# A change to a kernel

A Trainium2 kernel in Tile for eight cores. Each change is traced through the code before it is run; then its result is given, and at the end why.

## The inputs

From the reference program:

~~~python
D_MODEL = 1024
BATCH = 1
SEQ = 512
DEPTH = 2
N_ATT_HEADS = 8
HEAD_DIM = 64
ATT_W = N_ATT_HEADS * HEAD_DIM
N_IDX_HEADS = 4
IDX_DIM = HEAD_DIM
INDEX_TOPK_MAX = 256
Q_BLOCK = 128
D_SSM = D_MODEL
SSM_HEAD_DIM = 64
N_SSM_HEADS = D_SSM // SSM_HEAD_DIM
N_GROUPS = 2
D_STATE = 128
CONV_K = 4
CHUNK = 128
CONV_CH = D_SSM + 2 * N_GROUPS * D_STATE
ROPE_THETA = 10000.0
EPS = 1e-6
NEG = -1e30
IN_SIZES = (ATT_W, HEAD_DIM, HEAD_DIM, ATT_W,
            N_IDX_HEADS * IDX_DIM, IDX_DIM, N_IDX_HEADS,
            D_SSM, CONV_CH, N_SSM_HEADS,
            D_MODEL, D_MODEL)
N_IN = sum(IN_SIZES)
kernel_name = 'hybrid_dsa_ssd_gated_merge_adaln'
_drawn_inputs = setup_float32
def setup_float32(seed: int = 0) -> dict:
    key = jax.random.key(0)
    ks = jax.random.split(key, 16)
    f32 = jnp.float32
    x = jax.random.normal(ks[0], (BATCH, SEQ, D_MODEL), f32)
    c = jax.random.normal(ks[1], (BATCH, D_MODEL), f32)
    w_ada = jax.random.normal(ks[2], (DEPTH, D_MODEL, 3 * D_MODEL), f32) * (0.5 * D_MODEL ** -0.5)
    b_ada = jax.random.normal(ks[3], (DEPTH, 3 * D_MODEL), f32) * 0.02
    norm_g = 1.0 + 0.05 * jax.random.normal(ks[4], (DEPTH, D_MODEL), f32)
    w_in = jax.random.normal(ks[5], (DEPTH, D_MODEL, N_IN), f32) * D_MODEL ** -0.5
    conv_w = jax.random.normal(ks[6], (DEPTH, CONV_K, CONV_CH), f32) * CONV_K ** -0.5
    conv_b = jax.random.normal(ks[7], (DEPTH, CONV_CH), f32) * 0.02
    dt0 = jnp.exp(jax.random.uniform(ks[8], (DEPTH, N_SSM_HEADS), f32, math.log(1e-3), math.log(1e-1)))
    dt_bias = dt0 + jnp.log(-jnp.expm1(-dt0))
    a_log = jnp.log(jax.random.uniform(ks[9], (DEPTH, N_SSM_HEADS), f32, 1.0, 16.0))
    d_skip = 1.0 + 0.1 * jax.random.normal(ks[10], (DEPTH, N_SSM_HEADS), f32)
    ssm_norm_g = 1.0 + 0.05 * jax.random.normal(ks[11], (DEPTH, D_SSM), f32)
    w_branch_a = jax.random.normal(ks[12], (DEPTH, ATT_W, D_MODEL), f32) * ATT_W ** -0.5
    w_branch_s = jax.random.normal(ks[13], (DEPTH, D_SSM, D_MODEL), f32) * D_SSM ** -0.5
    w_out = jax.random.normal(ks[14], (DEPTH, D_MODEL, D_MODEL), f32) * D_MODEL ** -0.5
    final_g = 1.0 + 0.05 * jax.random.normal(ks[15], (D_MODEL,), f32)
    return {'x': x, 'c': c, 'w_ada': w_ada, 'b_ada': b_ada, 'norm_g': norm_g, 'w_in': w_in,
            'conv_w': conv_w, 'conv_b': conv_b, 'dt_bias': dt_bias, 'a_log': a_log, 'd_skip': d_skip,
            'ssm_norm_g': ssm_norm_g, 'w_branch_a': w_branch_a, 'w_branch_s': w_branch_s,
            'w_out': w_out, 'final_g': final_g}
def setup_float32(seed=0):
    import zlib
    import numpy as np
    out = dict(_drawn_inputs(seed))
    spreads = {}
    factors = {'b_ada': 2.943, 'norm_g': 3.164, 'conv_b': 8.0, 'd_skip': 3.542, 'ssm_norm_g': 4.864}
    for name, (base, spread) in spreads.items():
        noise = np.random.default_rng([zlib.crc32(name.encode()), seed]).standard_normal(out[name].shape)
        drawn = base * np.exp(spread * noise) if base else spread * noise
        out[name] = __import__('jax').numpy.asarray(drawn.astype(out[name].dtype))
    for name, factor in factors.items():
        out[name] = (out[name] * factor).astype(out[name].dtype)
    return out
def setup_inputs():
    return {k: jnp.asarray(v).astype(jnp.bfloat16) for k, v in setup_float32(0).items()}
~~~

## The kernel

This version passes the check below. Parts that the changes do not touch are left out, as marked.

~~~python
import numpy as np
import ml_dtypes
from concourse import mybir, bass
A = mybir.AluOpType
F = mybir.ActivationFunctionType
AX = mybir.AxisListType
BF = mybir.dt.bfloat16
F32 = mybir.dt.float32
F32R = mybir.dt.float32r
G8 = [list(range(8))]
def input_shard_spec():
    s = ("core_a", "core_b", "hbm")
    return {"x": (None, s, None), "w_ada": (None, None, s)}
def _tables():
    L, hd = 512, 64
    inv = 10000.0 ** (-np.arange(0, hd, 2, dtype=np.float32) / hd)
    ang = np.arange(L, dtype=np.float32)[:, None] * inv.astype(np.float32)[None, :]
    ang = np.concatenate([ang, ang], -1)
    cos, sin = np.cos(ang), np.sin(ang)
    sgn = np.concatenate([-np.ones(32), np.ones(32)]).astype(np.float32)
    rope = np.stack([cos, sin * sgn[None]], 1).astype(np.float32)
    ropeT = np.stack([cos.T, (sin * sgn[None]).T], 1)
# ... lines 23 to 31 left out
def kernel(tc, ins, outs):
    nc = tc.nc
    V, S, T, P, SY = nc.vector, nc.scalar, nc.tensor, nc.gpsimd, nc.sync
# ... lines 35 to 46 left out
    with ExitStack() as es:
# ... lines 48 to 50 left out
        pc = es.enter_context(tc.psum_pool(name="pc", bufs=4))
        pss = es.enter_context(tc.psum_pool(name="ps", bufs=4))
        es.enter_context(tc.manual_schedule(engines={mybir.EngineType.SP, mybir.EngineType.PE, mybir.EngineType.DVE, mybir.EngineType.Activation, mybir.EngineType.Pool}))
        def cps(name):
            return pc.tile([128, 512], F32, name=name, tag="c")
        def sps(name):
            return pss.tile([128, 512], F32, name=name, tag="s")
        def exchange(stream, *items):
            with tc.collective(replica_groups=G8, shared_outs=[d for d, *_ in items], sems=len(items), stream=stream) as cc:
                for i, (d, s_, kind, pat) in enumerate(items):
                    cc.remote_dma_broadcast_einops(d, s_, remote_sem=cc.sems[i], **{kind: pat})
                for i, (d, *_) in enumerate(items):
                    cc.wait_inc(cc.sems[i], 16, acquire=[d])
        AG = ("repeat", "R p f -> S p R f")
        A2A = ("rearrange", "R p (S f) -> S p R f")
        def load(dst, src, step):
            for k in range(0, dst.shape[1], step):
                SY.dma_start(out=dst[:, k:k + step], in_=src[:, k:k + step])
        def kp(src):
            return src.rearrange("(k p) n -> p k n", p=128)
        stg = cp.tile([72, 128], BF, name="stg")
        stb = cp.tile([48, 128], BF, name="stb")
        brow = cp.tile([1, 2, 3, 128], BF, name="brow")
        cst = cp.tile([128, 5, 128], BF, name="cst")
        warm = cp.tile([1, 8], F32, name="warm")
# ... lines 76 to 78 left out
        S.dma_start(out=cst[:, 0], in_=cst_d[:, 0, :])
        wada = [wp.tile([128, 8, 384], BF, name=f"wada{l}", tag="wo1", bufs=1) for l in range(2)]
        load(wada[0], kp(ins["w_ada"][0]), 4)
        xr = ap.tile([64, 1024], BF, name="xr", tag="fc", bufs=5)
        S.dma_start(out=xr[:], in_=ins["x"][0])
        identf_t = cp.tile([128, 128], F32, name="identf")
        S.dma_start(out=stg[8:24, :], in_=ins["norm_g"].rearrange("l (k p) -> (l k) p", p=128))
        S.dma_start(out=stg[24:72, :], in_=ins["b_ada"].rearrange("l (k p) -> (l k) p", p=128))
        S.dma_start(out=identf_t[:], in_=idf_d[:, :])
        S.dma_start(out=cst[:, 1:5], in_=cst_d[:, 1:5, :])
        grp = pid // 4
        offs = [pid * 128, 1024 + grp * 128, 1280 + grp * 128]
        hp = cp.tile([128, 3, 2, 2], BF, name="hp")
        rope = cp.tile([64, 2, 64], F32, name="rope")
        causal = cp.tile([128, 256], F32, name="causal")
        ropeT = cp.tile([64, 2, 512], F32, name="ropeT")
        W = [{}, {}]
        def load_loc(l, halves=(0, 1)):
            w = W[l]
            wl = kp(w_in[l])
            if 0 in halves:
                w["loc"] = wp.tile([128, 8, 468], BF, name="wloc", tag="wloc", bufs=1)
            for kh in halves:
                ks = slice(kh * 4, kh * 4 + 4)
                for c0, c1, o in ((0, 324, 1152), (324, 452, 512), (452, 468, 4036)):
                    SY.dma_start(out=w["loc"][:, ks, c0:c1], in_=wl[:, ks, o:o + c1 - c0])
        def load_bc(l):
            W[l]["bc"] = wp.tile([128, 8, 512], BF, name="wbc", tag="wbc", bufs=1)
            load(W[l]["bc"], kp(w_in[l])[:, :, 3524:4036], 4)
        def load_col(l, a, b):
            if a == 0:
                W[l]["col"] = wp.tile([128, 8, 640], BF, name="wcol", tag="wcol", bufs=1)
            for c0, o, n in [(0, 2500 + pid * 128, 128), (128, 1476 + pid * 128, 128), (256, pid * 64, 64), (320, 640 + pid * 64, 64),
                             (384, 4052 + pid * 128, 128), (512, 5076 + pid * 128, 128)][a:b]:
                load(W[l]["col"][:, :, c0:c0 + n], kp(w_in[l])[:, :, bass.ds(o, n)], 8 if l == 0 else 4)
        gscr = cp.tile([1, 8], F32, name="gscr")
        gscb = cp.tile([1, 8], BF, name="gscb")
        def gate_on(apx):
            SY.dma_start(out=gscr[0:1, 0:1] if apx.dtype == F32 else gscb[0:1, 0:2], in_=apx)
        def load_out(l, nm):
# ... lines 119 to 121 left out
            if nm == "o":
                ts = [ap.tile([128, 4, 1024], BF, name="wo0", tag="hall1"), wp.tile([128, 4, 1024], BF, name="wo1", tag="wo1", bufs=1)]
            else:
                ts = [wp.tile([128, nk, 1024], BF, name="w" + nm, tag="w" + nm, bufs=1)]
# ... lines 126 to 134 left out
        identf = identf_t[:]
        identb = cst[:, 0, :]
        u1b, t2b, negdup = cst[:, 1, :], cst[:, 2, :], cst[:, 3, :]
        onesf_t = cp.tile([128, 128], F32, name="onesf")
        P.memset(onesf_t[:], 1.0)
        onesf = onesf_t[:]
        maskz = cp.tile([128, 2, 256], BF, name="maskz")
        P.memset(maskz[:], 0.0)
        wz = maskz[:].rearrange("p a b -> p (a b)")
        zrow = cp.tile([1, 128], BF, name="zrow")
        V.memset(zrow[:], 0.0)
        onesb = cp.tile([1, 512], BF, name="onesb")
        V.memset(onesb[:], 1.0)
        def trans(dst_ps, src, ident):
            T.transpose(dst_ps, src, ident)
        pT = pc.tile([128, 128], BF, name="pT", tag="c")
        trans(pT[:, 0:8], stg[0:8, :], identb[0:8, 0:8])
        cT = cp.tile([128, 8], F32, name="cT")
        V.tensor_copy(cT[:], pT[:, 0:8])
        th = cp.tile([128, 8], F32, name="th")
        S.activation(th[:], cT[:], F.Tanh, scale=0.5)
        sc = cp.tile([128, 8], F32, name="sc")
        sqr = ap.tile([64, 1024], BF, name="sqr", tag="fc", bufs=5)
        ssq0 = cp.tile([64, 1], F32, name="ssq0")
# ... lines 159 to 161 left out
        schl = cp.tile([128, 8, 2], BF, name="schl")
        V.tensor_copy(schl[:, :, 0], sc[:])
        V.tensor_tensor(schl[:, :, 1], sc[:], schl[:, :, 0], A.subtract)
        xT_ps = pc.tile([128, 8, 64], BF, name="xT_ps", tag="c")
        for k in range(8):
            trans(xT_ps[:, k], xr[:, k * 128:(k + 1) * 128], identb[0:64, 0:64])
        xT = ap.tile([128, 8, 64], F32, name="xT", tag="xT", bufs=2)
        V.tensor_copy(xT[:], xT_ps[:])
        prB = cp.tile([128, 48], F32, name="prB")
        hpf = cp.tile([128, 3, 2, 2], F32, name="hpf")
        Dc = cp.tile([128, 2], F32, name="Dc")
        browh = cp.tile([1, 2, 3, 128], BF, name="browh")
        mhalf = cp.tile([128, 1], F32, name="mhalf")
        V.memset(mhalf[:], -0.5)
        def rs_bcast(ms_of, n, width, name):
            ms = ap.tile([64, width], F32, name=name + "ms", tag="ms")
            V.tensor_scalar(ms[:], ms_of, 1.0 / n, 1e-6, A.mult, A.add)
            rs = ap.tile([64, width], F32, name=name + "rs", tag="rs")
            P.tensor_tensor(rs[:], ms[:], mhalf[0:64, :].to_broadcast([64, width]), A.pow)
            return rs
        def bcast_rows(rs, width, name, mk=cps):
            rb = mk(name + "rb")
            for j in range(width):
                T.matmul(rb[:, j * 64:(j + 1) * 64], lhsT=rs[:, j:j + 1].to_broadcast([64, 128]), rhs=identf[0:64, 0:64], start=True, stop=True)
            return rb
        def warmup(n):
            wps = cps("wps")
            for _ in range(n):
                T.matmul(wps[:], lhsT=wz[:, 0:128], rhs=wz[:], start=True, stop=True)
        moda = []
        def small_loads():
            for i in range(3):
                SY.dma_start(out=stb[24 + i * 8:32 + i * 8, :], in_=conv_w.rearrange("l t c -> (l t) c")[:, bass.ds(offs[i], 128)])
                SY.dma_start(out=brow[0:1, :, i, :], in_=conv_b[:, bass.ds(offs[i], 128)].unsqueeze(0))
            for i, n in enumerate(("dt_bias", "a_log", "d_skip")):
                SY.dma_start(out=hp[:, i], in_=ins[n][:, bass.ds(pid * 2, 2)].unsqueeze(0).to_broadcast([128, 2, 2]))
            SY.dma_start(out=stb[0:16, :], in_=ins["ssm_norm_g"].rearrange("l (k p) -> (l k) p", p=128))
            SY.dma_start(out=stb[16:24, :], in_=ins["final_g"].rearrange("(k p) -> k p", p=128))
        def modulation(l):
            mps = pss.tile([128, 6], F32, name="mps", tag="s")
            for m in range(3):
                for k in range(8):
                    T.matmul(mps[:, m * 2:m * 2 + 2], lhsT=wada[l][:, k, m * 128:(m + 1) * 128], rhs=schl[:, k, :], start=(k == 0), stop=(k == 7))
            modl = cp.tile([128, 3], F32, name=f"modl{l}")
            V.tensor_reduce(modl[:], mps[:].rearrange("p (a b) -> p a b", b=2), axis=AX.X, op=A.add)
            if l == 0:
                gate_on(modl[0:1, 0:1])
            ma = cp.tile([128, 8, 3], F32, name=f"moda{l}")
            exchange("m", (ma[:], modl[:], *AG))
            moda.append(ma)
# ... lines 212 to 214 left out
        prT_ps = pc.tile([128, 72], BF, name="prT_ps", tag="c")
        trans(prT_ps[:], stg[:], identb[0:72, 0:72])
        prT = cp.tile([128, 72], F32, name="prT")
# ... lines 218 to 220 left out
        xh = ap.tile([128, 8, 64], F32, name="xh", tag="fc", bufs=5)
# ... lines 222 to 225 left out
        for hf in range(2):
# ... lines 227 to 229 left out
        mod = cp.tile([128, 2, 24], F32, name="mod")
        A1 = cp.tile([128, 2, 8], F32, name="A1")
        gate = cp.tile([128, 2, 8], F32, name="gate")
        def mod_finish(l):
            V.tensor_tensor(mod[:, l].rearrange("p (r m) -> p r m", m=3), moda[l][:],
                            prT[:, 24 + 24 * l:48 + 24 * l].rearrange("p (r m) -> p r m", m=3), A.add)
            V.scalar_tensor_tensor(A1[:, l], mod[:, l, 8:16], 1.0, prT[:, 8 + 8 * l:16 + 8 * l], A.add, A.mult)
            V.tensor_scalar(gate[:, l], mod[:, l, 16:24], 0.5, None, A.mult)
        def late_params():
            ps_ = pc.tile([128, 48], BF, name="prB_ps", tag="c")
            trans(ps_[:], stb[:], identb[0:48, 0:48])
            V.tensor_copy(hpf[:], hp[:])
            S.activation(hpf[:, 1], hpf[:, 1], F.Exp)
            V.tensor_copy(Dc[0:64, :], hpf[0:64, 2, :, 0])
            V.tensor_copy(Dc[64:128, :], hpf[64:128, 2, :, 1])
            V.tensor_scalar(browh[:], brow[:], 0.5, None, A.mult)
            V.tensor_scalar(hpf[:, 1], hpf[:, 1], -1.0, None, A.mult)
            prps.append(ps_)
        prps = []
        def late_params2():
            V.tensor_copy(prB[:, 0:24], prps[0][:, 0:24])
            V.tensor_scalar(prB[:, 24:48], prps[0][:, 24:48], 0.5, None, A.mult)
        def bc(apx):
            return apx.unsqueeze(2).to_broadcast([128, apx.shape[1], 64])
        def rowsum(dst, sq, ks):
            for k in ks:
                T.matmul(dst, lhsT=sq[:, k], rhs=onesf[:, 0:1] if sq.dtype == F32 else t2b[:, 127:128], start=(k == ks[0]), stop=(k == ks[-1]))
        def split_hl(src, dst):
            V.tensor_copy(dst[:, 0], src)
            V.tensor_tensor(dst[:, 1], src, dst[:, 0], A.subtract)
        def projT(ps_of, wt, cs, ks, rhs, np_, first=0, last=None):
            last = last or (lambda c, k: k == ks[-1])
            for c in cs:
                for k in ks:
                    T.matmul(ps_of(c), lhsT=wt(k, c * 128), rhs=rhs[:, 0:np_, k, :], start=(k == first), stop=last(c, k))
        dgs = {}
        def build_dg(l, i):
            dg = ap.tile([128, 4, 128], F32R if l == 0 else BF, name="dg", tag="dg", bufs=3)
            col = 24 + i * 8 + l * 4
            for t in range(4):
                if l == 0 and i != 2:
                    S.activation(dg[:, t], identf, F.Copy, scale=prB[:, col + t:col + t + 1])
                else:
                    P.tensor_scalar(dg[:, t], identf, prB[:, col + t:col + t + 1], None, A.mult)
            dgs[i] = dg
        xsum = [None]
        xdz = []
        TK = [[9, 4, 6, 1, 2, 1, 1, 1, 1], [3, 3, 7, 1, 3, 1, 1, 1, 1]]
        rs0 = None
        for l in range(2):
            hp_prec = l == 0
            AD = F32 if hp_prec else BF
            SD = F32R if hp_prec else BF
            npass = 2 if hp_prec else 1
            PW = 64 * npass
            w = W[l]
            h = ap.tile([128, 8, 64], F32, name="h", tag="fc", bufs=5)
            hl = ap.tile([128, 2, 8, 64], BF, name="hl", tag="hl")
            hli = ap.tile([128, 8, 2, 64], BF, name="hli", tag="fs", bufs=4)
# ... lines 289 to 295 left out
            else:
                rs1 = rs_bcast(xsum[0], 1024, 1, "n1")
                xh = ap.tile([128, 8, 64], F32, name="xh", tag="fc", bufs=5)
                V.tensor_tensor(xh[:], xT[:], bc(A1[:, l]), A.mult)
                warmup(3)
                rb = bcast_rows(rs1, 1, "n1")
                rbs = ap.tile([128, 64], F32, name="rbs", tag="rd")
                S.activation(rbs[:], rb[:, 0:64], F.Copy)
# ... lines 304 to 310 left out
            hall = [ap.tile([128, 8, 8, 64], BF, name=f"hall{i}", tag=f"hall{i}") for i in range(npass)]
# ... lines 312 to 315 left out
            xz = ap.tile([128, 4, 2, 128], SD, name="xdz", tag="xdz")
            P.memset(xz[:].bitcast(F32) if l == 0 else xz[:], 0.0)
            xdz.append(xz)
            if l == 1:
                warmup(7)
            loc = cps("loc")
            for k in range(8):
                T.matmul(loc[:, 0:468], lhsT=hli[:, k].rearrange("p i f -> p (i f)"), rhs=w["loc"][:, k], start=(k == 0), stop=(k == 7))
            bcp = sps("bcp")
            def bcproj(cs):
                projT(lambda c: bcp[:, c * PW:(c + 1) * PW], lambda k, c0: w["bc"][:, k, c0:c0 + 128], cs, range(8), hl, npass)
            ll = ap.tile([64, 468], F32, name="ll", tag="fs", bufs=4)
# ... lines 328 to 332 left out
            def rope_rows(dst, src, nh, tag):
                s3 = src.rearrange("p (h d) -> p h d", d=64)
                B = ap.tile([64, nh, 64], F32, name="ropeB", tag=tag)
                V.tensor_tensor(dst, s3, rope[:, 0:1, :].to_broadcast([64, nh, 64]), A.mult)
                V.tensor_tensor(B[:, :, 0:32], s3[:, :, 32:64], rope[:, 1:2, 0:32].to_broadcast([64, nh, 32]), A.mult)
                V.tensor_tensor(B[:, :, 32:64], s3[:, :, 0:32], rope[:, 1:2, 32:64].to_broadcast([64, nh, 32]), A.mult)
                V.tensor_tensor(dst, dst, B[:], A.add)
            qk = ap.tile([64, 6, 64], F32, name="qk", tag="qk")
# ... lines 341 to 347 left out
            trans(tp[:, 128:192], qk[:, 2:4].rearrange("p a b -> p (a b)"), identf[0:64, 0:64])
            def cmm(pp, i, ps):
                for k in range(8):
                    T.matmul(pp[:], lhsT=w["col"][:, k, i * 128:(i + 1) * 128], rhs=hall[ps][:, :, k, :], start=(k == 0 and ps == 0), stop=(k == 7 and ps == npass - 1))
            def cproj(i, pp):
                for ps in range(npass):
                    cmm(pp, i, ps)
                return pp
# ... lines 356 to 359 left out
            wi = ap.tile([128, 4], F32, name="wi", tag="wi")
            dtl = ap.tile([128, 16], F32, name="dtl", tag="dtl")
            kvs = ap.tile([128, 128], AD, name="kvs", tag="kvs")
# ... lines 363 to 369 left out
            kr = ap.tile([64, 2, 64], F32, name="kr", tag="kr")
            kiT = ap.tile([128, 64], F32, name="kiT", tag="kiT")
# ... lines 372 to 374 left out
            qiT = ap.tile([128, 2, 64], F32, name="qiT", tag="qiT")
            V.tensor_copy(qiT[:].rearrange("p a b -> p (a b)"), tp[:, 64:192])
            kia = ap.tile([128, 8, 64], F32, name="kia", tag="kia")
            dta = ap.tile([128, 8, 2], F32, name="dta", tag="dta")
# ... lines 379 to 386 left out
            kva = ap.tile([128, 8, 128], AD, name="kva", tag="kva")
# ... lines 388 to 390 left out
            bcl = ap.tile([128, 256], AD, name="bcl", tag="bcl")
            bca = ap.tile([128, 8, 256], AD, name="bca", tag="big")
# ... lines 393 to 401 left out
            def convin(i, src):
                xp = ap.tile([128, 515], SD, name=f"xp{i}", tag="xp", bufs=2)
                V.memset(xp[:, 0:3].bitcast(F32) if hp_prec else xp[:, 0:3], 0.0)
                S.activation(xp[:, 3:515] if i == 0 else xp[:, 3:515].rearrange("p (r f) -> p r f", f=64), src, F.Copy)
                return xp
            def conv(i, xp, odt):
                dg = dgs[i]
                cv = sps(f"cv{i}")
                for t in range(4):
                    T.matmul(cv[:], lhsT=dg[:, t], rhs=xp[:, t:t + 512], start=(t == 0), stop=False)
                T.matmul(cv[:], lhsT=browh[0:1, l, i], rhs=onesb[0:1, :], start=False, stop=True)
                tt = ap.tile([128, 512], F32, name="tt", tag="fs", bufs=4)
                S.activation(tt[:], cv[:], F.Tanh)
                o = ap.tile([128, 512], odt, name=f"cvo{i}", tag=f"cvo{i}")
                V.scalar_tensor_tensor(o[:], tt[:], 1.0, cv[:], A.add, A.mult)
                return o
# ... lines 418 to 428 left out
            for b in range(2):
                r = ap.tile([128, 2, 256], F32, name="relu", tag="relu", bufs=2)
# ... lines 431 to 437 left out
            for hh in (0, 2, 1, 3):
                ns = ap.tile([128, 256], F32, name="score", tag="score", bufs=2)
# ... lines 440 to 457 left out
            ml = ap.tile([128, 128], F32, name="ml", tag="ml")
            tk = [score, 0]
            def topk(n):
                for _ in range(n):
                    i = tk[1] // 2
                    if tk[1] >= 31:
                        return
                    if tk[1] % 2 == 0:
                        V.max(ml[:, i * 8:i * 8 + 8], tk[0][:])
                    else:
                        nx = ap.tile([128, 256], F32, name="work", tag="work", bufs=2)
                        V.match_replace(nx[:], ml[:, i * 8:i * 8 + 8], tk[0][:], -3e38)
                        tk[0] = nx
                    tk[1] += 1
            tks = iter(TK[l])
            def topseg():
                topk(next(tks))
            dx = ap.tile([128, 4, 2], F32, name="dx", tag="dx")
# ... lines 476 to 478 left out
            da = ap.tile([128, 4, 2], F32, name="da", tag="da")
# ... lines 480 to 482 left out
            dw = ap.tile([128, 4, 2], F32, name="dw", tag="dw")
            V.tensor_scalar(dw[:], da[:], 2.0, None, A.add)
            V.reciprocal(dw[:], dw[:])
            dy = ap.tile([128, 4, 2], F32, name="dy", tag="dy")
            V.scalar_tensor_tensor(dy[:], da[:], 2.0, dw[:], A.mult, A.mult)
            for _ in range(2):
                ey = ap.tile([128, 4, 2], F32, name="ey", tag="ey")
# ... lines 490 to 498 left out
            dt = ap.tile([128, 4, 2], F32, name="dt", tag="dt")
            V.scalar_tensor_tensor(dt[:], dx[:], 0.0, dy[:], A.max, A.add)
            adt = ap.tile([128, 4, 2], F32, name="adt", tag="adt")
            topk(1)
            V.tensor_tensor(adt[:], dt[:], hpf[:, 1, l].unsqueeze(1).to_broadcast([128, 4, 2]), A.mult)
            ahl = ap.tile([128, 2, 4, 2], BF, name="ahl", tag="ahl")
# ... lines 505 to 513 left out
            qs = ap.tile([128, 512], BF, name="qs", tag="qs")
            tga = ap.tile([64, 512], F32, name="tga", tag="fs", bufs=4)
            S.activation(tga[:], qp[64:128, :], F.Tanh, scale=0.5)
            gsr = ap.tile([64, 512], AD, name="gsr", tag="mr", bufs=4)
            V.scalar_tensor_tensor(gsr[:], tga[:], 1.0, qp[64:128, :], A.add, A.mult)
            rot = ap.tile([64, 512], F32, name="rot", tag="fs", bufs=4)
            for hf in range(2):
                S.activation(rot[hf * 32:hf * 32 + 32, :], qp[32 - hf * 32:64 - hf * 32, :], F.Copy)
            q1 = ap.tile([64, 512], F32, name="q1", tag="fs", bufs=4)
            S.activation(q1[:], qp[0:64, :], F.Copy)
            nacs = ap.tile([128, 4, 2], F32, name="nacs", tag="nacs")
            V.tensor_scalar(nacs[:].rearrange("p c h -> p (c h)"), nap[:, 0:8], -1.0, None, A.mult)
            cd = ap.tile([128, 4, 2], F32, name="cd", tag="cd")
# ... lines 527 to 530 left out
            qall = ap.tile([128, 8, 64], BF, name="qall", tag="qall")
            gar = ap.tile([64, 8, 64], AD, name="gar", tag="gar")
# ... lines 533 to 535 left out
            E = []
            for hh in range(2):
                sg = cps("sg")
                e = ap.tile([128, 4, 128], F32, name="E", tag="ex", bufs=4)
# ... lines 540 to 565 left out
            btp = pss.tile([128, 512], F32 if hp_prec else BF, name="btp", tag="s")
# ... lines 567 to 576 left out
            tt = ap.tile([128, 512], F32, name="tt", tag="fs", bufs=4)
            zc = ap.tile([128, 512], F32, name="zc", tag="fs", bufs=4)
            S.activation(tt[:], zp[:], F.Tanh, scale=0.5)
            S.activation(zc[:], zp[:], F.Copy)
            cbs = ap.tile([128, 512], F32, name="cbs", tag="fs", bufs=4)
            S.activation(cbs[:], cb[:], F.Copy)
            bk = ap.tile([128, 3, 128], BF, name="bk", tag="bk")
            S.activation(bk[:].rearrange("p c n -> p (c n)"), btp[:, 0:384], F.Copy)
            X = ap.tile([128, 512], F32, name="X", tag="ex", bufs=4)
            S.activation(X[:], ac[:], F.Exp)
            S.activation(tt[:], tt[:], F.Copy, bias=1.0)
            M = []
            for hh in range(2):
                m = ap.tile([128, 4, 128], SD, name="M", tag="mr", bufs=4)
# ... lines 591 to 593 left out
            sz = ap.tile([128, 512], F32, name="sz", tag="sz")
            P.tensor_tensor(sz[:], tt[:], zc[:], A.mult)
            xd2 = ap.tile([128, 4, 128], BF, name="xd2", tag="xd2")
# ... lines 597 to 600 left out
            for hh in range(2):
                xv = xdz[l][:, :, hh, hh * 64:hh * 64 + 64]
                V.tensor_tensor(xd2[:, :, hh * 64:hh * 64 + 64], xv, E[hh][:, :, 127:128].to_broadcast([128, 4, 64]), A.mult)
            topseg()
            stp = sps("stp")
            for c in range(3):
                T.matmul(stp[:, c * 128:c * 128 + 128], lhsT=bk[:, c], rhs=xd2[:, c], start=True, stop=True)
            yp = sps("yp")
            for c in range(4):
# ... lines 610 to 612 left out
            pv = None
            prev = []
            for c in range(3):
                pn = ap.tile([128, 128], SD, name="pv", tag="pv", bufs=3)
# ... lines 617 to 629 left out
            y1 = ap.tile([128, 512], F32, name="y1", tag="fs", bufs=4)
            V.scalar_tensor_tensor(y1[:], xs[:], Dc[:, l:l + 1], yp[:], A.mult, A.add)
            topseg()
            yx = ap.tile([128, 384], F32, name="yx", tag="fs", bufs=4)
# ... lines 634 to 637 left out
            y2 = ap.tile([128, 512], F32, name="y2", tag="y2")
            V.scalar_tensor_tensor(y2[:], y1[:], 0.5, sz[:], A.mult, A.mult)
            yg = ap.tile([128, 8, 64], F32, name="yg", tag="yg")
            exchange("y", (yg[:], y2[:], *A2A))
            topk(31)
            mlB = ap.tile([64, 128], F32, name="mlB", tag="mlB")
            V.tensor_copy(mlB[:], ml[64:128, ::-1])
            V.tensor_tensor(mlB[:], mlB[:], ml[0:64, :], A.max)
            Tm = ap.tile([64, 1], F32, name="Tm", tag="Tm")
            V.tensor_reduce(Tm[:], mlB[:], axis=AX.X, op=A.min)
            Td = ap.tile([128, 1], F32, name="Td", tag="Td")
# ... lines 649 to 652 left out
            glt = {}
            def glproj(i):
                gp = sps(f"gp{i}")
                cproj(3 + i, gp)
                glt[i] = (ap.tile([128, 512], AD, name=f"tg{i}", tag="mr", bufs=4), gp)
            def gltanh(i):
                S.activation(glt[i][0][:], glt[i][1][:], F.Tanh, scale=0.5)
            if l == 1:
                glproj(1)
                gltanh(1)
                glproj(0)
                gltanh(0)
            lgs = []
            for g in range(4):
                lg = cps(f"lg{g}")
                for i in range(npass):
                    T.matmul(lg[:], lhsT=qall[:, 2 * g:2 * g + 2, :].rearrange("p a b -> p (a b)"), rhs=kall[i], start=(i == 0), stop=False)
                lgs.append(lg)
            ysq = ap.tile([128, 8, 64], AD, name="ysq", tag="fs", bufs=4)
            def ysum():
                yss = sps("yss")
                S.activation(ysq[:], yg[:], F.Square)
                for g in range(2):
                    rowsum(yss[0:64, g:g + 1], ysq, range(g * 4, g * 4 + 4))
                return yss
            if l == 1:
                yss = ysum()
            else:
                glproj(1)
                gltanh(1)
            for g in range(4):
                T.matmul(lgs[g][:], lhsT=negdup, rhs=maskz[:].rearrange("p a b -> p (a b)"), start=False, stop=True)
            if l == 0:
                glproj(0)
            vv = ap.tile([128, 4, 64], AD, name="vv", tag="vv")
            sga = ap.tile([128, 4, 64], AD, name="sga", tag="sga")
# ... lines 689 to 691 left out
            yn = ap.tile([128, 8, 64], F32, name="yn", tag="fs", bufs=4)
            P.tensor_tensor(yn[:], yg[:], bc(prB[:, 8 * l:8 + 8 * l]), A.mult)
            pr, mxs, sms = [], [], []
            def softmax1(g):
                mx = ap.tile([128, 1], F32, name="mx", tag="mx", bufs=2)
                V.reduce_max(mx[:], lgs[g][:], axis=AX.X)
                V.tensor_scalar(mx[:], mx[:], -0.125, None, A.mult)
                p = ap.tile([128, 512], AD, name="p", tag="ex", bufs=4)
                sm = ap.tile([128, 1], F32, name="sm", tag="sm", bufs=2)
                S.activation(p[:], lgs[g][:], F.Exp, bias=mx[:], scale=0.125, accum_out=sm[:])
                pr.append(p)
                sms.append(sm)
            def softmax2(g):
                rc = ap.tile([128, 1], F32, name="rc", tag="rc", bufs=2)
                V.reciprocal(rc[:], sms[g][:])
                V.tensor_scalar(pr[g][:], pr[g][:], rc[:], None, A.mult)
            if l == 1:
                yrs = rs_bcast(yss[0:64, 0:2], 512, 2, f"y{l}")
            softmax1(0)
            softmax1(1)
            softmax2(0)
            softmax1(2)
            softmax2(1)
            softmax1(3)
            softmax2(2)
            softmax2(3)
            if l == 0:
                yss = ysum()
                yrs = rs_bcast(yss[0:64, 0:2], 512, 2, f"y{l}")
            gts = ap.tile([128, 2, 8, 64], AD, name="gts", tag="big")
            if l == 0:
                gltanh(0)
            exchange("g", (gts[:, 1], glt[1][0][:], *A2A))
            m2 = ap.tile([128, 512], F32, name="m2", tag="y2")
            def yspart(hf):
                ysp = sps("ysp")
                projT(lambda c: ysp[:, (c - hf * 4) * PW:(c - hf * 4 + 1) * PW], w["s"], range(hf * 4, hf * 4 + 4), range(8), ynhl, npass)
                pv4 = ysp[:, 0:4 * PW].rearrange("p (c i f) -> p c i f", i=npass, f=64)
                src = pv4[:, :, 0]
                if npass == 2:
                    t_ = ap.tile([128, 4, 64], F32, name="gtmp", tag="fs", bufs=4)
                    S.activation(t_[:], pv4[:, :, 0], F.Copy)
                    V.tensor_tensor(t_[:], t_[:], pv4[:, :, 1], A.add)
                    src = t_[:]
                V.scalar_tensor_tensor(m2[:, hf * 256:hf * 256 + 256].rearrange("p (c f) -> p c f", f=64), gts[:, 1, hf * 4:hf * 4 + 4], 1.0, src, A.add, A.mult)
            og = ap.tile([128, 4, 64], F32, name="og", tag="og")
            oghl = ap.tile([128, 2, 4, 64], BF, name="oghl", tag="oghl")
            op = pss.tile([64, 512], F32, name="op", tag="s")
            pts = []
            def ptrans(g):
                ptp = pc.tile([128, 512], AD, name="ptp", tag="c")
                for t in range(4):
                    trans(ptp[:, t * 128:(t + 1) * 128], pr[g][:, t * 128:(t + 1) * 128], idl)
                pt = ap.tile([128, 512], AD, name="pt", tag="mr", bufs=4)
                if g % 2:
                    V.tensor_copy(pt[:], ptp[:])
                else:
                    S.activation(pt[:], ptp[:], F.Copy)
                pts.append(pt)
            def pvmul(g):
                gl = slice(g * 128, g * 128 + 128)
                for t in range(4):
                    T.matmul(op[:, gl], lhsT=vv[:, t], rhs=pts[g][:, t * 128:(t + 1) * 128], start=(t == 0), stop=(t == 3))
            def ogate(gs):
                for e in range(2):
                    es_ = slice(e * 64, e * 64 + 64)
                    V.scalar_tensor_tensor(og[es_, gs], op[:].rearrange("p (g e f) -> p g e f", e=2, f=64)[:, gs, e], 0.5, sga[es_, gs], A.mult, A.mult)
                V.tensor_copy(oghl[:, 0, gs], og[:, gs])
                if npass == 2:
                    V.tensor_tensor(oghl[:, 1, gs], og[:, gs], oghl[:, 0, gs], A.subtract)
            ptrans(0)
            ptrans(1)
            yb = bcast_rows(yrs, 2, f"y{l}", sps)
            ybs = ap.tile([128, 128], F32, name="ybs", tag="work", bufs=2)
            S.activation(ybs[:], yb[:, 0:128], F.Copy)
            ynhl = ap.tile([128, 2, 8, 64], BF, name="ynhl", tag="ynhl")
            for g in range(2):
                gs = slice(g * 4, g * 4 + 4)
                P.tensor_tensor(yn[:, gs], yn[:, gs], ybs[:, g * 64:g * 64 + 64].unsqueeze(1).to_broadcast([128, 4, 64]), A.mult)
            for g in range(2):
                gs = slice(g * 4, g * 4 + 4)
                S.activation(ynhl[:, 0, gs], yn[:, gs], F.Copy)
                if npass == 2:
                    P.tensor_tensor(ynhl[:, 1, gs], yn[:, gs], ynhl[:, 0, gs], A.subtract)
            pvmul(0)
            ptrans(2)
            pvmul(1)
            if l == 1:
                yspart(0)
            ptrans(3)
            exchange("g", (gts[:, 0], glt[0][0][:], *A2A))
            ogate(slice(0, 2))
            pvmul(2)
            pvmul(3)
            ogate(slice(2, 4))
            if l == 0:
                modulation(1)
            if l == 0:
                yspart(0)
            yspart(1)
            if l == 0:
                load_loc(1)
# ... lines 794 to 800 left out
            mg = ap.tile([128, 8, 64], F32, name="mg", tag="fc", bufs=5)
            mghl = ap.tile([128, 2, 8, 64], BF, name="mghl", tag="mghl")
            xn = ap.tile([128, 8, 64], F32, name="xT", tag="xT", bufs=2)
            xsq = ap.tile([128, 8, 64], F32, name="xsq", tag="fc", bufs=5)
# ... lines 805 to 820 left out
            if l == 1:
                fps = []
                fh = ap.tile([128, 8, 64], F32, name="fh", tag="fc", bufs=5)
            def xoc(c):
                return xo[c // 4][:, (c % 4) * PW:(c % 4 + 1) * PW]
# ... lines 826 to 829 left out
            for hf in range(2):
                ks = slice(hf * 4, hf * 4 + 4)
                xo4 = xo[hf][:, 0:4 * PW].rearrange("p (c i f) -> p c i f", i=npass, f=64)
                src = xo4[:, :, 0]
                if npass == 2:
                    xt = ap.tile([128, 4, 64], F32, name="xt", tag="fs", bufs=4)
                    S.activation(xt[:], xo4[:, :, 0], F.Copy)
                    V.tensor_tensor(xt[:], xt[:], xo4[:, :, 1], A.add)
                    src = xt[:]
                xu = ap.tile([128, 4, 64], F32, name="xu", tag="fs", bufs=4)
                V.tensor_tensor(xu[:], src, bc(gate[:, l, ks]), A.mult)
                (V if hf else P).tensor_tensor(xn[:, ks], xu[:], xT[:, ks], A.add)
                S.activation(xsq[:, ks], xn[:, ks], F.Square)
                if l == 1:
                    V.tensor_tensor(fh[:, ks], xn[:, ks], bc(prB[:, 16 + hf * 4:20 + hf * 4]), A.mult)
                    fp = cps("fp")
                    for k in range(4):
                        trans(fp[0:64, k * 128:(k + 1) * 128], fh[:, hf * 4 + k], identf)
                    fps.append(fp)
            xT = xn
            rowsum(xs2[0:64, 0:1], xsq, range(8))
            xsum[0] = xs2[0:64, 0:1]
        rsf = rs_bcast(xsum[0], 1024, 1, "fin")
        for half in range(2):
            cols = slice(half * 512, half * 512 + 512)
            orow = ap.tile([64, 512], BF, name="orow", tag="relu", bufs=2)
# ... lines 856 to 859 left out
            oall = ap.tile([64, 8, 512], BF, name="oall", tag=f"hall{half}")
# ... lines 861 to 863 left out
~~~

## The check

Each version is built for the chip and then run in the instruction-level simulator with its race detector on. The run must end, and the outputs must be finite and agree with the reference within bounds. A version can fail by a data race, a semaphore race, a deadlock, NaN or inf, wrong values, a read of memory that it has not written, or a refusal by the build. The simulator fills memory that was never written with NaN and refuses most reads of bytes that still belong to an earlier tile. Tile gives a tile its slot at its first write; tiles of one tag take their slots in the order in which the code first writes them, while other ready work may be reordered; a deadlock over slots is found when the kernel is built. The race detector takes semaphore waits and drains, with what follows from them, as order. Queue order serves between TensorE's matmuls and transposes, except in the row-tile case below; on another engine it does not order a compute instruction's write after an earlier compute instruction's read, whatever the distance. It also counts as data races, when nothing orders them, two engines on one PSUM bank and 32-partition quadrant, reads included; two matmuls from different row tiles of one tiling mode into one bank and quadrant; and two Pool instructions in which different Q7 cores both read or both write the same 16 partitions, the cores being counted from each operand's start partition. A wait on an engine's compute instruction covers its earlier compute instructions. Most reads of SBUF or PSUM bytes last written under another tensor's name are refused, padding included.

## Change 1, to the kernel above

~~~diff
--- before.py
+++ after.py
@@ -297,7 +297,7 @@
                 rs1 = rs_bcast(xsum[0], 1024, 1, "n1")
                 xh = ap.tile([128, 8, 64], F32, name="xh", tag="fc", bufs=5)
                 V.tensor_tensor(xh[:], xT[:], bc(A1[:, l]), A.mult)
-                warmup(3)
+                warmup(1)
                 rb = bcast_rows(rs1, 1, "n1")
                 rbs = ap.tile([128, 64], F32, name="rbs", tag="rd")
                 S.activation(rbs[:], rb[:, 0:64], F.Copy)
@@ -317,7 +317,7 @@
             P.memset(xz[:].bitcast(F32) if l == 0 else xz[:], 0.0)
             xdz.append(xz)
             if l == 1:
-                warmup(7)
+                warmup(6)
             loc = cps("loc")
             for k in range(8):
                 T.matmul(loc[:, 0:468], lhsT=hli[:, k].rearrange("p i f -> p (i f)"), rhs=w["loc"][:, k], start=(k == 0), stop=(k == 7))
@@ -602,6 +602,21 @@
                 xv = xdz[l][:, :, hh, hh * 64:hh * 64 + 64]
                 V.tensor_tensor(xd2[:, :, hh * 64:hh * 64 + 64], xv, E[hh][:, :, 127:128].to_broadcast([128, 4, 64]), A.mult)
             topseg()
+            lgs = []
+            def lgqk(g):
+                lg = cps(f"lg{g}")
+                for i in range(npass):
+                    T.matmul(lg[:], lhsT=qall[:, 2 * g:2 * g + 2, :].rearrange("p a b -> p (a b)"), rhs=kall[i], start=(i == 0), stop=False)
+                lgs.append(lg)
+            glt = {}
+            def glproj(i, passes):
+                if i not in glt:
+                    glt[i] = (ap.tile([128, 512], AD, name=f"tg{i}", tag="mr", bufs=4), sps(f"gp{i}"))
+                for ps in passes:
+                    cmm(glt[i][1], 3 + i, ps)
+            def gltanh(i):
+                S.activation(glt[i][0][:], glt[i][1][:], F.Tanh, scale=0.5)
+            lgqk(0)
             stp = sps("stp")
             for c in range(3):
                 T.matmul(stp[:, c * 128:c * 128 + 128], lhsT=bk[:, c], rhs=xd2[:, c], start=True, stop=True)
@@ -610,6 +625,12 @@
                 sl = slice(c * 128, c * 128 + 128)
                 for hh in range(2):
                     T.matmul(yp[:, sl], lhsT=xdz[l][:, c, hh], rhs=M[hh][:, c], start=(hh == 0), stop=(hh == 1))
+            lgqk(1)
+            lgqk(2)
+            lgqk(3)
+            if l == 1:
+                glproj(1, range(npass))
+                gltanh(1)
             pv = None
             prev = []
             for c in range(3):
@@ -639,6 +660,15 @@
             V.scalar_tensor_tensor(y2[:], y1[:], 0.5, sz[:], A.mult, A.mult)
             yg = ap.tile([128, 8, 64], F32, name="yg", tag="yg")
             exchange("y", (yg[:], y2[:], *A2A))
+            if l == 0:
+                modulation(1)
+                glproj(1, (0,))
+            else:
+                glproj(0, range(npass))
+                gltanh(0)
+                wps = sps("wps")
+                for _ in range(6):
+                    T.matmul(wps[:], lhsT=identb, rhs=hall[0][:, :, 0, :], start=True, stop=True)
             topk(31)
             mlB = ap.tile([64, 128], F32, name="mlB", tag="mlB")
             V.tensor_copy(mlB[:], ml[64:128, ::-1])
@@ -650,48 +680,26 @@
                 V.tensor_scalar(Td[hf * 64:hf * 64 + 64], Tm[:], -1e29, None, A.max)
             for hf in range(2):
                 V.tensor_scalar(maskz[hf * 64:hf * 64 + 64, hf], score[hf * 64:hf * 64 + 64], Td[hf * 64:hf * 64 + 64], None, A.is_lt)
-            glt = {}
-            def glproj(i):
-                gp = sps(f"gp{i}")
-                cproj(3 + i, gp)
-                glt[i] = (ap.tile([128, 512], AD, name=f"tg{i}", tag="mr", bufs=4), gp)
-            def gltanh(i):
-                S.activation(glt[i][0][:], glt[i][1][:], F.Tanh, scale=0.5)
-            if l == 1:
-                glproj(1)
-                gltanh(1)
-                glproj(0)
-                gltanh(0)
-            lgs = []
-            for g in range(4):
-                lg = cps(f"lg{g}")
-                for i in range(npass):
-                    T.matmul(lg[:], lhsT=qall[:, 2 * g:2 * g + 2, :].rearrange("p a b -> p (a b)"), rhs=kall[i], start=(i == 0), stop=False)
-                lgs.append(lg)
-            ysq = ap.tile([128, 8, 64], AD, name="ysq", tag="fs", bufs=4)
-            def ysum():
-                yss = sps("yss")
-                S.activation(ysq[:], yg[:], F.Square)
-                for g in range(2):
-                    rowsum(yss[0:64, g:g + 1], ysq, range(g * 4, g * 4 + 4))
-                return yss
-            if l == 1:
-                yss = ysum()
-            else:
-                glproj(1)
-                gltanh(1)
             for g in range(4):
                 T.matmul(lgs[g][:], lhsT=negdup, rhs=maskz[:].rearrange("p a b -> p (a b)"), start=False, stop=True)
             if l == 0:
-                glproj(0)
+                glproj(1, (1,))
+            gts = ap.tile([128, 2, 8, 64], AD, name="gts", tag="big")
             vv = ap.tile([128, 4, 64], AD, name="vv", tag="vv")
             sga = ap.tile([128, 4, 64], AD, name="sga", tag="sga")
             for hf in range(2):
                 P.tensor_copy(vv[hf * 64:hf * 64 + 64], va[hf * 64:hf * 64 + 64].rearrange("p (t e) f -> p t e f", e=2)[:, :, hf])
                 P.tensor_copy(sga[hf * 64:hf * 64 + 64], gar[:].rearrange("p (k e) f -> p k e f", e=2)[:, :, hf])
+            if l == 1:
+                exchange("g", (gts[:, 1], glt[1][0][:], *A2A), (gts[:, 0], glt[0][0][:], *A2A))
             yn = ap.tile([128, 8, 64], F32, name="yn", tag="fs", bufs=4)
             P.tensor_tensor(yn[:], yg[:], bc(prB[:, 8 * l:8 + 8 * l]), A.mult)
-            pr, mxs, sms = [], [], []
+            ysq = ap.tile([128, 8, 64], AD, name="ysq", tag="fs", bufs=4)
+            S.activation(ysq[:], yg[:], F.Square)
+            yss = sps("yss")
+            for g in range(2):
+                rowsum(yss[0:64, g:g + 1], ysq, range(g * 4, g * 4 + 4))
+            pr, sms = [], []
             def softmax1(g):
                 mx = ap.tile([128, 1], F32, name="mx", tag="mx", bufs=2)
                 V.reduce_max(mx[:], lgs[g][:], axis=AX.X)
@@ -705,23 +713,6 @@
                 rc = ap.tile([128, 1], F32, name="rc", tag="rc", bufs=2)
                 V.reciprocal(rc[:], sms[g][:])
                 V.tensor_scalar(pr[g][:], pr[g][:], rc[:], None, A.mult)
-            if l == 1:
-                yrs = rs_bcast(yss[0:64, 0:2], 512, 2, f"y{l}")
-            softmax1(0)
-            softmax1(1)
-            softmax2(0)
-            softmax1(2)
-            softmax2(1)
-            softmax1(3)
-            softmax2(2)
-            softmax2(3)
-            if l == 0:
-                yss = ysum()
-                yrs = rs_bcast(yss[0:64, 0:2], 512, 2, f"y{l}")
-            gts = ap.tile([128, 2, 8, 64], AD, name="gts", tag="big")
-            if l == 0:
-                gltanh(0)
-            exchange("g", (gts[:, 1], glt[1][0][:], *A2A))
             m2 = ap.tile([128, 512], F32, name="m2", tag="y2")
             def yspart(hf):
                 ysp = sps("ysp")
@@ -736,17 +727,18 @@
                 V.scalar_tensor_tensor(m2[:, hf * 256:hf * 256 + 256].rearrange("p (c f) -> p c f", f=64), gts[:, 1, hf * 4:hf * 4 + 4], 1.0, src, A.add, A.mult)
             og = ap.tile([128, 4, 64], F32, name="og", tag="og")
             oghl = ap.tile([128, 2, 4, 64], BF, name="oghl", tag="oghl")
-            op = pss.tile([64, 512], F32, name="op", tag="s")
-            pts = []
+            pts, ptps = [], []
             def ptrans(g):
                 ptp = pc.tile([128, 512], AD, name="ptp", tag="c")
                 for t in range(4):
                     trans(ptp[:, t * 128:(t + 1) * 128], pr[g][:, t * 128:(t + 1) * 128], idl)
+                ptps.append(ptp)
+            def ptcopy(g):
                 pt = ap.tile([128, 512], AD, name="pt", tag="mr", bufs=4)
                 if g % 2:
-                    V.tensor_copy(pt[:], ptp[:])
+                    V.tensor_copy(pt[:], ptps[g][:])
                 else:
-                    S.activation(pt[:], ptp[:], F.Copy)
+                    S.activation(pt[:], ptps[g][:], F.Copy)
                 pts.append(pt)
             def pvmul(g):
                 gl = slice(g * 128, g * 128 + 128)
@@ -759,35 +751,54 @@
                 V.tensor_copy(oghl[:, 0, gs], og[:, gs])
                 if npass == 2:
                     V.tensor_tensor(oghl[:, 1, gs], og[:, gs], oghl[:, 0, gs], A.subtract)
+            ynhl = ap.tile([128, 2, 8, 64], BF, name="ynhl", tag="ynhl")
+            def ynorm():
+                yb = bcast_rows(yrs, 2, f"y{l}", sps)
+                ybs = ap.tile([128, 128], F32, name="ybs", tag="work", bufs=2)
+                S.activation(ybs[:], yb[:, 0:128], F.Copy)
+                for g in range(2):
+                    gs = slice(g * 4, g * 4 + 4)
+                    P.tensor_tensor(yn[:, gs], yn[:, gs], ybs[:, g * 64:g * 64 + 64].unsqueeze(1).to_broadcast([128, 4, 64]), A.mult)
+            def ysplit():
+                for g in range(2):
+                    gs = slice(g * 4, g * 4 + 4)
+                    S.activation(ynhl[:, 0, gs], yn[:, gs], F.Copy)
+                    if npass == 2:
+                        P.tensor_tensor(ynhl[:, 1, gs], yn[:, gs], ynhl[:, 0, gs], A.subtract)
+            softmax1(0)
+            softmax1(1)
+            softmax2(0)
+            yrs = rs_bcast(yss[0:64, 0:2], 512, 2, f"y{l}")
+            if l == 0:
+                gltanh(1)
+                exchange("g", (gts[:, 1], glt[1][0][:], *A2A))
             ptrans(0)
+            softmax1(2)
+            softmax2(1)
+            ynorm()
             ptrans(1)
-            yb = bcast_rows(yrs, 2, f"y{l}", sps)
-            ybs = ap.tile([128, 128], F32, name="ybs", tag="work", bufs=2)
-            S.activation(ybs[:], yb[:, 0:128], F.Copy)
-            ynhl = ap.tile([128, 2, 8, 64], BF, name="ynhl", tag="ynhl")
-            for g in range(2):
-                gs = slice(g * 4, g * 4 + 4)
-                P.tensor_tensor(yn[:, gs], yn[:, gs], ybs[:, g * 64:g * 64 + 64].unsqueeze(1).to_broadcast([128, 4, 64]), A.mult)
-            for g in range(2):
-                gs = slice(g * 4, g * 4 + 4)
-                S.activation(ynhl[:, 0, gs], yn[:, gs], F.Copy)
-                if npass == 2:
-                    P.tensor_tensor(ynhl[:, 1, gs], yn[:, gs], ynhl[:, 0, gs], A.subtract)
+            ptcopy(0)
+            softmax1(3)
+            ysplit()
+            softmax2(2)
+            ptcopy(1)
+            softmax2(3)
+            if l == 0:
+                glproj(0, range(npass))
+                gltanh(0)
+                exchange("g", (gts[:, 0], glt[0][0][:], *A2A))
+            op = pss.tile([64, 512], F32, name="op", tag="s")
             pvmul(0)
             ptrans(2)
+            ptcopy(2)
             pvmul(1)
-            if l == 1:
-                yspart(0)
+            ogate(slice(0, 2))
             ptrans(3)
-            exchange("g", (gts[:, 0], glt[0][0][:], *A2A))
-            ogate(slice(0, 2))
+            ptcopy(3)
+            yspart(0)
             pvmul(2)
             pvmul(3)
             ogate(slice(2, 4))
-            if l == 0:
-                modulation(1)
-            if l == 0:
-                yspart(0)
             yspart(1)
             if l == 0:
                 load_loc(1)
@@ -827,13 +838,18 @@
                 projT(xoc, w["o"], range(8), range(hf * 4, hf * 4 + 4), mghl, npass, -1, lambda c, k: k == 7 and c % 4 == 3)
             if l == 0:
                 mod_finish(1)
+            xts = []
+            if npass == 2:
+                for hf in range(2):
+                    xt = ap.tile([128, 4, 64], F32, name="xt", tag="fs", bufs=4)
+                    S.activation(xt[:], xo[hf][:, 0:4 * PW].rearrange("p (c i f) -> p c i f", i=npass, f=64)[:, :, 0], F.Copy)
+                    xts.append(xt)
             for hf in range(2):
                 ks = slice(hf * 4, hf * 4 + 4)
                 xo4 = xo[hf][:, 0:4 * PW].rearrange("p (c i f) -> p c i f", i=npass, f=64)
                 src = xo4[:, :, 0]
                 if npass == 2:
-                    xt = ap.tile([128, 4, 64], F32, name="xt", tag="fs", bufs=4)
-                    S.activation(xt[:], xo4[:, :, 0], F.Copy)
+                    xt = xts[hf]
                     V.tensor_tensor(xt[:], xt[:], xo4[:, :, 1], A.add)
                     src = xt[:]
                 xu = ap.tile([128, 4, 64], F32, name="xu", tag="fs", bufs=4)
@@ -842,12 +858,14 @@
                 S.activation(xsq[:, ks], xn[:, ks], F.Square)
                 if l == 1:
                     V.tensor_tensor(fh[:, ks], xn[:, ks], bc(prB[:, 16 + hf * 4:20 + hf * 4]), A.mult)
-                    fp = cps("fp")
+                    fps.append(cps("fp"))
+                    if hf:
+                        rowsum(xs2[0:64, 0:1], xsq, range(8))
                     for k in range(4):
-                        trans(fp[0:64, k * 128:(k + 1) * 128], fh[:, hf * 4 + k], identf)
-                    fps.append(fp)
+                        trans(fps[hf][0:64, k * 128:(k + 1) * 128], fh[:, hf * 4 + k], identf)
             xT = xn
-            rowsum(xs2[0:64, 0:1], xsq, range(8))
+            if l == 0:
+                rowsum(xs2[0:64, 0:1], xsq, range(8))
             xsum[0] = xs2[0:64, 0:1]
         rsf = rs_bcast(xsum[0], 1024, 1, "fin")
         for half in range(2):
~~~

### Trace

1. Hunks in order.
 - warmup(3)→(1) and (7)→(6): fewer matmuls into a "c" tile.
 - After `xd2`: `lgqk`, `glproj`, `gltanh` defined; lg0 (tag "c") before `stp`.
 - After `yp`: lg1 to lg3; in layer 1 gp1 (tag "s") and tg1 (tag "mr").
 - After exchange "y": layer 0 runs `modulation(1)` and pass 0 of gp1; layer 1 runs gp0, its tanh and six dummy matmuls.
 - Old glproj, lgs and ysum block removed; `gts` tile call moved up; layer 1 joins two "g" exchanges in one; yn and ysq swap order in "fs".
 - Softmax sequence, ptrans/ptcopy split, ynorm/ysplit, first "g" exchange and gp0 of layer 0 reordered.
 - `op` and `yspart(0)` moved.
 - xt copies for both halves before the loop; final rowsum moved between fp tiles.

2. Warmups. `warmup` only writes a tile that nobody reads. Counts 1 and 6 leave `wps` written and released. Closed.

3. Tag "c", 4 slots. Does lg0 to lg3 starve a later tile? The next printed "c" tile is ptp0 in `ptrans(0)`. Before it come `softmax1(0)` and `softmax1(1)`, whose `V.reduce_max(mx[:], lgs[g][:]...)` and Exp are the last readers of lg0 and lg1. ptp0 takes lg0's slot, ptp1 lg1's. `softmax1(2)` precedes `ptrans(1)`, and `softmax1(3)` precedes `ptrans(2)`, so ptp2 and ptp3 find free slots. Between lg3 and softmax the printed PSUM tiles (gp, mps, wps, yss) all use `sps` or `pss`. The state loop's lines 617 to 629 are partly left out; a "c" tile there would wait for a softmax that comes later. The printed lines show none, so this stays an open risk, not a finding.

4. Tag "s", 4 slots, layer 1: stp, yp, gp1 are three before the state loop; one more fits. gp1 is freed by `gltanh(1)` at once, since that Tanh reads only gp1. After y1 yp is gone; gp0, wps, yss, yb, op and ysp follow, each read soon after its write.
 Layer 0: mps freed by the `tensor_reduce`; gp1 is held until `gltanh(1)` after `softmax2(0)`. Meanwhile yss is one more, and yb comes after gp1 is freed. At the end op plus two ysp make three. No cycle.

5. Is gp1 of layer 0 a correct accumulation when other matmuls come between its passes? `cmm` uses `start=(k == 0 and ps == 0)` and stop at k=7, ps=1. Between them come mask matmuls into lg banks. The Trainium skill's PSUM page says `first_mm` clears bits of its own 2 KiB bank only. Each tile has its own bank, so 16 products still add. The lg groups stay open likewise: start at i=0, then the negdup matmul with start=False. yss comes after gp1 closes.

6. qall is filled by an exchange placed before. The line that sets `kall` is left out; of the gaps that the matmul has moved over, the diff shows the maskz one, and the others belong to the state loop and yx. No printed line contradicts it.

7. `modulation(1)` earlier: is `wada[1]` there? It shares tag "wo1", bufs=1. Its load is in lines left out, but between the new and the old place the hunks and listing show everything (Td and maskz lines, vv and sga lines), and no load. So it was loaded before the new place. `load_out` for "o" takes that slot; an earlier reader only widens the gap. `ma` is a fresh "cp" tile, so peers overwrite nothing. `mod_finish(1)` still follows.

8. wo0 takes tag "hall1" together with wo1, likely after the old modulation, which is after the new `glproj(0, range(npass))`. `load_col(1, ...)` does not occur before line 794. Closed.

9. Tag "mr", 4 slots. Layer 0 writes: gsr, M0, M1, tg1, pt0 (gsr's slot), pt1 (M0's), tg0 (M1's), pt2 (tg1's, after its exchange), pt3 (pt0's, after `pvmul(0)`). In code order `ptcopy(1)` precedes `gltanh(0)`, `pvmul(0)` precedes `ptcopy(3)`. Layer 1: tg1, tg0, pt0, pt1, then pt2 and pt3 after the joint exchange. No wait points forward.

10. gts, tag "big", shares with bca. The tile call does not take the slot; the first write is the exchange, after bca's readers. In layer 1 the two items are `gts[:, 1]` and `gts[:, 0]`, disjoint, with `sems=len(items)` giving two semaphores, each waited to 16 with its own `acquire`. Two sends sharing a semaphore, each waited to 16, would be the hazard; here they do not.

11. Softmax: p0 is normalised by `softmax2(0)` before `ptrans(0)`; `softmax2(1)`, (2), (3) each precede their ptrans. mx, sm, rc have two slots: sm0 is freed by `softmax2(0)` before sm2 is written, sm1 by `softmax2(1)` before sm3. pts is appended in order 0,1,2,3 and each `pvmul(g)` follows ptcopy(g). `ogate(slice(0, 2))` reads op after pvmul(1), and Tile's same-bank tracking orders pvmul(2) after it.

12. `yrs` is set before `ynorm()` runs; ybs takes "work" after topk(31). ysplit writes ynhl before `yspart(0)`, which needs gts[:, 1], exchanged earlier in both layers.

13. Dummy matmuls: `identb` [128,128] against `hall[0][:, :, 0, :]`, 8·64 = 512 columns, one bank, both bf16. The shape is that of cmm's operand; hall0 is filled. Legal.

14. Tag "fs": yn, ysq, gtmp twice, then xt0, xt1, xu0, xu1. Two xt held plus two xu make 4, with earlier tiles read before; xu0 frees before any further need. `xts[hf]` indexes 0 and 1. ACT reading xo[1] meets DVE on xo[0], separate tiles and banks; the add on a bank waits for the xt copy.

15. Final: hf=1 runs `rowsum` after both xsq halves are written, then transposes into `fps[1]`. In layer 0 the rowsum stays after the loop. xs2 is written before `rs_bcast`.

16. No fault is found in printed lines. The riskiest access is lg0 to lg3 holding all four "c" banks across the state loop; the `softmax1` reads before each ptrans close the printed part. Forecast: a pass, with deadlock over an unseen "c" tile as the chief alternative.

Verdict before the run: it passes the check (chance of passing: 77 in 100).

### Result

The version passed the check.

## Why change 1 passed

A near version deadlocked:

~~~text
concourse.bass_interp.DeadlockException: Deadlock detected!
Tile wps_1896 (needed by I-1897, InstMatmult from kernel.py::190) is waiting for a slot of tag 'c' of pool 'pc' (bufs=4); all of that tag's slots are held by lg0_1819, lg1_1834, lg2_1836, lg3_1838.
If the tiles on a line above must be live at the same time, raise bufs= for their tag or give some of them another tag.
Core 0, ins I-1898, InstMatmult from kernel.py::190 deadlocked waiting for instruction I-1897, InstMatmult from kernel.py::190 to start in instruction I-1898
Core 0, ins I-1899, InstMatmult from kernel.py::190 deadlocked waiting for instruction I-1898, InstMatmult from kernel.py::190 to start in instruction I-1899
[cut]
~~~

From that version to this one:

~~~diff
--- before.py
+++ after.py
@@ -667,5 +667,7 @@
                 glproj(0, range(npass))
                 gltanh(0)
-                warmup(6)
+                wps = sps("wps")
+                for _ in range(6):
+                    T.matmul(wps[:], lhsT=identb, rhs=hall[0][:, :, 0, :], start=True, stop=True)
             topk(31)
             mlB = ap.tile([64, 128], F32, name="mlB", tag="mlB")
~~~

The tightest place is pool `pc`: `lg0` to `lg3` are written by `lgqk(0)` to `lgqk(3)` before the state loop and fill all four slots of tag "c". They stay held until `softmax1(g)` reads them with `V.reduce_max` and the Exp. Those reads need the closing matmul `lhsT=negdup`, `start=False, stop=True`, which TensorE issues later in the code.

The near version called `warmup(6)` between these points, in layer 1. `warmup` takes its tile with `cps("wps")`, tag "c". The message says that `wps_1896`, needed by I-1897, waits for a slot while `lg0_1819`, `lg1_1834`, `lg2_1836` and `lg3_1838` hold all four. I-1898 and I-1899 queue behind it. PE is in the `manual_schedule` engine set, and the Trainium skill's PSUM page says that matmuls start and complete in program order. So the `negdup` matmuls behind the warmup never run, no softmax frees an lg, and the wait is circular. The message gives the slot holders; the link through `negdup` comes from the code.

The passing version writes `wps = sps("wps")`, tag "s". In layer 1 `gltanh(0)` has by then read gp0, and no lg tile uses that tag. The next printed "c" tile is ptp0, written after `softmax1(0)` has read lg0. The deciding rule: a fifth tile of a four-slot tag must not be first written, on an engine whose order `manual_schedule` fixes and that must also finish the holders, before that engine's work that lets one holder be released.

On a chip. No chip run of this version is shown, and a pass in the simulator leaves that open.

The trace in hindsight. Step 3 decided it: it counted four "c" slots under lg0 to lg3, listed wps among the `sps` tiles and put ptp0 after `softmax1(0)`. It did not say that the pending `negdup` matmul is what turns a fifth "c" tile into a cycle.

Some steps are false in part. Step 1: "yn and ysq swap order in "fs"". That holds in layer 1 only; in layer 0 the old `ysum()` first wrote ysq after the softmaxes, so yn already came first. Step 4: "each read soon after its write" is wrong for wps, which no printed line reads; its slot frees once its six matmuls are done. Step 6's list of gaps also leaves out lines 610 to 612, which lg0's matmul moved over and the diff prints.

Step 6 (qall, kall) and step 10 ("bca's readers") rested on left-out lines. The pass settles step 3's doubt about an unseen "c" tile in the state loop; the near message also names only lg tiles as holders.

To carry over. When matmul groups are opened early and held across other TensorE work, check the pool tag of every PSUM tile first written before they close, including tiles that a helper such as `warmup` allocates inside itself.
